# A change to a kernel

A Trainium2 kernel in raw Bass. Each change is traced through the code before it is run; then its result is given, and at the end why.

## The inputs

From the reference program:

~~~python
D_MODEL = 1024
BATCH = 1
SEQ = 256
DEPTH = 2
CHUNK = 64
GLA_HEADS = 4
GLA_DK = 64
GLA_DV = 128
GLA_RANK = 16
GLA_TAU = 16.0
RET_HEADS = 4
RET_DK = 128
RET_DV = 128
ROPE_BASE = 10000.0
D_FF = 2816
N_EXPERTS = 8
TOP_K = 2
D_FF_EXPERT = 1408
EPS = 1e-6
GLA_QK = GLA_HEADS * GLA_DK
GLA_V = GLA_HEADS * GLA_DV
RET_QK = RET_HEADS * RET_DK
RET_V = RET_HEADS * RET_DV
MIX_WIDTH = GLA_V + RET_V
IN_SPLITS = (GLA_QK, GLA_QK, GLA_V, GLA_V, GLA_RANK, RET_QK, RET_QK, RET_V, RET_V)
IN_WIDTH = sum(IN_SPLITS)
N_DENSE = (DEPTH + 1) // 2
N_MOE = DEPTH // 2
F32 = jnp.float32
CTX_LEN = 256
GRID_W = 64
MLA_HEADS = 8
QK_NOPE_DIM = 64
QK_ROPE_DIM = 32
QK_HEAD_DIM = QK_NOPE_DIM + QK_ROPE_DIM
V_HEAD_DIM = 64
Q_LORA_RANK = 256
KV_LORA_RANK = 128
MLA_OUT = MLA_HEADS * V_HEAD_DIM
CONV_DIM = 512
CONV_K = 3
D_IN = Q_LORA_RANK + KV_LORA_RANK + QK_ROPE_DIM + 3 * CONV_DIM
KV_COL_START = Q_LORA_RANK
KV_COL_END = Q_LORA_RANK + KV_LORA_RANK + QK_ROPE_DIM
N_MOD = 9
def setup_inputs(seed=0):
    out = dict(first_inputs(seed))
    for name, value in second_inputs(seed + 1).items():
        if name != "x":
            out[name + "_2"] = value
    return out
def setup_inputs(seed=0):
    import zlib
    import numpy as np
    out = dict(_drawn_inputs(seed))
    spreads = {}
    factors = {'norm_mix_g': 3.209,
     'norm_ffn_g': 2.944,
     'gla_b_alpha': 4.683,
     'gla_norm_g': 8.0,
     'ret_gn_g': 4.386,
     'ret_gn_b': 4.281,
     'ctx_2': 3.833,
     'b_ada_2': 3.21,
     'q_norm_w_2': 8.0,
     'kv_norm_w_2': 8.0}
    for name, (base, spread) in spreads.items():
        noise = np.random.default_rng([zlib.crc32(name.encode()), seed]).standard_normal(out[name].shape)
        drawn = base * np.exp(spread * noise) if base else spread * noise
        out[name] = __import__('jax').numpy.asarray(drawn.astype(out[name].dtype))
    for name, factor in factors.items():
        out[name] = (out[name] * factor).astype(out[name].dtype)
    return out
~~~

## The kernel

This version passes the check below. Parts that the changes do not touch are left out, as marked.

~~~python
import math
from contextlib import ExitStack
import numpy as np
import concourse.bass as bass
from concourse import mybir
F32 = mybir.dt.float32
F32R = mybir.dt.float32r
I32 = mybir.dt.int32
U32 = mybir.dt.uint32
ALU = mybir.AluOpType
ACT = mybir.ActivationFunctionType
AX = mybir.AxisListType
P = 128
D = 1024
KT = D // P
SEQ = 256
# ... lines 17 to 26 left out
FFN_GROUP = 1408
GT = FFN_GROUP // P
D_FF = 2816
EXPERTS = 8
# ... lines 31 to 45 left out
for _n, _w in TABLES:
# ... lines 47 to 81 left out
    return np.concatenate([t[n] for n, _ in TABLES], axis=1).astype(np.float32)
# ... lines 83 to 86 left out
COL = {}
_at = 0
for _n, _w in VECTORS:
    COL[_n] = _at
# ... lines 91 to 93 left out
def program(nc, a, out):
    ctx = ExitStack()
    with ctx:
        arena_start = -(-nc.sbuf_base // 32) * 32
        arena_words = (nc.sbuf_top - arena_start) // 4 // 8 * 8
        ctx.enter_context(nc.sbuf_tensor("arena", [P, arena_words], F32))
        used = [0]
        def at(name, words, shape, dt=F32, where=None):
            if where is None:
                where = used[0]
                used[0] += -(-words // 8) * 8
                assert used[0] <= arena_words, (name, used[0], arena_words)
            return nc.alloc_sbuf_tensor_at(name, shape, dt, offset=arena_start + 4 * where), where
        X, _ = at("residual", 4096, [P, KT, 512])
        RING, ring_at = at("ring", 2048, [P, 4, 512])
        HN, hn_at = at("hn_split", 8192, [P, 8192], F32R)
        G, g_at = at("hidden_split", 2 * GT * 512, [P, 2 * GT * 512], F32R)
# ... lines 111 to 116 stand in the diff
        MOD1, _ = at("mod_first", 96, [P, 96])
        MOD2, _ = at("mod_second", 288, [P, 144, 2])
        COND1, _ = at("cond_first", 8, [P, KT])
        COND2, _ = at("cond_second", 16, [P, KT, 2])
        TRIG, _ = at("trig", 512, [P, 2, SEQ])
        RS, _ = at("rstd", 512, [P, 512])
        AB, _ = at("norm_scale", 16, [P, KT, 2])
        HG, _ = at("half_gate", 16, [P, KT, 2])
        WAL, _ = at("w_alpha", 512, [16, DEPTH, 256])
        ROUT, _ = at("router_w", 64, [P, KT, EXPERTS])
        SMALL, _ = at("small", 96, [P, 96])
        IDX, _ = at("expert_index", 8, [P, 8], U32)
        PACK, _ = at("vector_rows", 512, [P, PACKS, P], F32, mx_at)
# ... lines 130 to 135 stand in the diff
        ANG, _ = at("angles", 768, [P, 3, SEQ], F32, mx_at + 1024)
        QT, _ = at("gla_q", 512, [P, 2, SEQ], F32, g_at)
        KG, _ = at("gla_k", 512, [P, 2, SEQ], F32, g_at + 512)
        VG, _ = at("gla_v", 1024, [P, 2, 512], F32, g_at + 1024)
        RG_G, _ = at("gla_gate", 1024, [P, 4, SEQ], F32, g_at + 2048)
        RQ, _ = at("ret_q", 1024, [P, 4, SEQ], F32, g_at + 3072)
        RK, _ = at("ret_k", 1024, [P, 4, SEQ], F32, g_at + 4096)
        RV, _ = at("ret_v", 1024, [P, 2, 512], F32, g_at + 5120)
        RG_R, _ = at("ret_gate", 1024, [P, 4, SEQ], F32, g_at + 6144)
        GA, _ = at("gla_rank", 256, [16, SEQ], F32, g_at + 7168)
        GD, _ = at("gla_decay", 3584, [P, 7, 512], F32, g_at + 7424)
        QF, _ = at("gla_products", 2048, [P, 4, 512], F32, hn_at + 2048)
        KD, _ = at("gla_key_decayed", 1024, [P, 2, 512], F32, hn_at + 6144)
        SG, _ = at("gla_state", 768, [P, 3, 2, P], F32, hn_at + 7168)
        SC, _ = at("gla_scores", 1024, [P, 8, P], F32, mx_at)
        KR, _ = at("ret_key_rows", 1024, [P, 2, 4, P], F32, mx_at + 1024)
        QD, _ = at("ret_q_decayed", 1024, [P, 4, SEQ], F32, g_at)
        SR, _ = at("ret_scores", 1024, [P, 2, 4, P], F32, g_at + 7424)
        OG, _ = at("gla_out", 1024, [P, 4, SEQ], F32, g_at + 8448)
        OR, _ = at("ret_out", 1024, [P, 4, SEQ], F32, g_at + 9472)
        SR2, _ = at("ret_state", 1536, [P, 3, 4, P], F32, hn_at + 2048)
        SQO, _ = at("out_squares", 1024, [P, 1024], F32, ring_at)
        RTO, _ = at("out_rstd", 1024, [P, 1024], F32, ring_at + 1024)
        GATES, _ = at("expert_gates", 2048, [P, EXPERTS, SEQ], F32, mx_at)
        GB, _ = at("conv_gate_b", 2048, [P, 4, 512], F32, g_at)
        GC, _ = at("conv_gate_c", 2048, [P, 4, 512], F32, g_at + 2048)
        UP, _ = at("conv_in", 2064, [P, 4, 2, 258], F32, g_at + 4096)
        CQ, _ = at("latents", 1536, [P, 3, 512], F32, g_at + 6160)
        CNQ, _ = at("q_latent_split", 2048, [P, 2, 2, 512], F32R, ring_at)
        CNK, _ = at("kv_latent_split", 1024, [P, 2, 512], F32R, g_at + 10240)
        KPE, _ = at("rope_key", 512, [QK, 512], F32, mx_at)
        CY, _ = at("conv_out", 1024, [P, 2, 512], F32, mx_at + 512)
        RS2, _ = at("rstd_kv", 512, [P, 512], F32, mx_at + 1536)
        QH, _ = at("mla_q", 4096, [QK, 8, 512], F32, g_at)
        KH, _ = at("mla_k", 4096, [QK, 8, 512], F32, g_at + 4096)
        VH, _ = at("mla_v", 2048, [P, 4, 512], F32, g_at + 8192)
        PR, _ = at("mla_probs", 1024, [P, 2, 512], F32, g_at + 10240)
        PT, _ = at("mla_probs_t", 1024, [P, 2, 4, P], F32, mx_at + 512)
        PICK, _ = at("pick", 1024, [EXPERTS, EXPERTS, P], F32, g_at)
        XT, _ = at("final_rows", 2048, [P, 2, D], F32, g_at)
        XF, _ = at("final_columns", 2048, [P, KT, SEQ], F32, g_at + 2048)
        PS = [ctx.enter_context(nc.psum_tensor(f"bank{i}", [P, 512], F32)) for i in range(8)]
        def sem(name):
            return ctx.enter_context(nc.semaphore(name))
        start_loaded = sem("start_loaded")
        tokens_loaded = sem("tokens_loaded")
        small_loaded = sem("small_loaded")
        pick_loaded = sem("pick_loaded")
        raw_full = [sem(f"raw_full{i}") for i in range(3)]
# ... lines 185 to 190 stand in the diff
        unit_done = sem("unit_done")
        drained = [sem(f"drained{i}") for i in range(4)]
        x_updated = sem("x_updated")
        gated = sem("gated")
        mod_ready = sem("mod_ready")
        square_ready = sem("square_ready")
        square_summed = sem("square_summed")
        root_ready = sem("root_ready")
        scaled = sem("scaled")
        h_ready = sem("h_ready")
        h_high = sem("h_high")
        h_split = sem("h_split")
        silu_ready = sem("silu_ready")
        g_high = sem("g_high")
        g_split = sem("g_split")
        vector_steps = sem("vector_steps")
        scalar_steps = sem("scalar_steps")
        turned = sem("turned")
        turned_out = sem("turned_out")
        turned_out_cols = sem("turned_out_cols")
        cond_ready = sem("cond_ready")
        angle_ready = sem("angle_ready")
        trig_ready = sem("trig_ready")
# ... lines 214 to 227 left out
        S = stage
        def kcols(w, c0, n):
            return w.rearrange("(k p) n -> p k n", p=P)[:, :, c0:c0 + n]
# ... lines 231 to 247 left out
        for layer in range(DEPTH):
# ... lines 249 to 260 left out
        for layer in range(DEPTH):
# ... lines 262 to 281 left out
        def ffn_weights(name):
            i = int(name[-1])
            if name == "ffn1.1":
# ... lines 285 to 287 left out
            if name == "ffn1.0":
                gate, upw, dn = a["ffn_w1"][0], a["ffn_w3"][0], a["ffn_w2"][0]
            else:
                x = "1" if name.startswith("ffna") else "2"
                both = a[f"w_ffn{x}_in_2"][i]
# ... lines 293 to 313 stand in the diff
            return WS[:, s, part, 0:kts * n].rearrange("p (k n) -> p k n", k=kts)
        def hn(part, T):
            return HN[:, part * 4096:part * 4096 + KT * T].rearrange("p (k t) -> p k t", k=KT)
        def gs(part, T):
            return G[:, part * GT * T:(part + 1) * GT * T].rearrange("p (k t) -> p k t", k=GT)
        def tab(name, rows=P):
            c, w = TABLE_AT[name]
            return TAB[0:rows, c:c + w]
# ... lines 322 to 324 left out
        for layer in range(DEPTH):
            ORDER += [f"in1.{layer}", f"out1.{layer}", f"ffn1.{layer}"]
        for layer in range(DEPTH):
# ... lines 328 to 330 left out
        for name in ORDER:
            XU[name] = _x
            if name in FFN:
                turns, T, _ = FFN[name]
# ... lines 335 to 357 left out
        blk = ctx.enter_context(nc.Block())
        @blk.sync
        def _(sp):
# ... lines 361 to 365 left out
            def load_block(n):
                w, c0, cols, kts = blocks[n]
                if n >= 3:
                    sp.wait_ge(split_both, last_unit[n - 3] + 1)
                dst, src = raw_block(n % 3, kts, cols), w.rearrange("(k p) n -> p k n", p=P)[:, :, c0:c0 + cols]
# ... lines 371 to 380 left out
            def load_ffn(name):
                turns = FFN[name][0]
                u0, n0 = PH[name]
                gate, up, down = ffn_weights(name)
                with sp.Fori(0, turns) as g:
                    for p in range(15):
                        s = (n0 + p) % 3
                        sp.wait_ge(split_both, g * 30 + (u0 + 2 * (p - 2)))
                        dst = RAW[:, s, :].rearrange("p (k n) -> p k n", n=256)
# ... lines 390 to 427 left out
        def _(pe):
            mm = pe.matmul
# ... lines 430 to 434 left out
            def unit(u, slot, ps, x_parts, kts=KT, n=P, wait_k=None, g=None):
# ... lines 436 to 452 left out
            def ada_product(place, weights, cond, bank=4):
                for k in range(KT):
                    x = mm(PS[bank][:, place], weights[:, k, :], cond[:, k, :], start=k == 0, stop=k == KT - 1)
                x.then_inc(ada_done, 1)
# ... lines 457 to 466 stand in the diff
                for k in range(KT):
                    pe.wait_ge(square_ready, 8 * n + k + 1)
                    mm(PS[5][:, 0:T], tab("ones"), RING[:, k % 4, 0:T], start=k == 0, stop=k == KT - 1)\
# ... lines 470 to 475 left out
            def ffn(name):
                turns, T, n_ada = FFN[name]
# ... lines 478 to 481 left out
                with pe.Fori(0, turns) as g:
                    for p in range(30):
                        u, slot = g * 30 + (u0 + p), (u0 + p) % 3
                        if p < 2 * GT:
                            pe.wait_ge(drained[p % 2], g * GT + (dr[p % 2] + p // 2))
                            unit(u, slot, PS[p % 2][:, 0:T], (hn(0, T), hn(1, T)))
                        else:
                            m = p - 2 * GT
                            if name == "ffn1.1":
                                pe.wait_ge(gated, g * 8 + (4 + m - 1))
                            else:
# ... lines 493 to 508 stand in the diff
                for m in range(KT):
# ... lines 510 to 512 left out
            for i in range(PACKS):
                n = min(P, N_COLS - i * P)
                x = pe.transpose(PS[0][:, i * P:i * P + n], PACK[0:n, i, :], tab("ident")[0:n, 0:n])
            x.then_inc(S["first_turned"], 1)
            pe.wait_ge(S["positions_float"], 1)
            mm(PS[1][:, 0:SEQ], tab("ones")[0:1, :], POSF[:, :], start=True, stop=True).then_inc(S["positions_spread"], 1)
# ... lines 519 to 527 left out
            pe.wait_ge(S["cond_made"], 3)
            for layer in range(DEPTH):
# ... lines 530 to 573 left out
                def outputs(ready, place, scores, values, query, state, signal):
                    pe.wait_ge(*ready)
                    for h in range(HEADS):
                        for t in range(2):
                            b, c0 = PS[place(h)[0]], place(h)[1] + t * P
# ... lines 579 to 629 left out
                extra = {5: alpha, 12: gla_scores, 14: gla_updates, 16: gla_outputs,
# ... lines 631 to 633 left out
                for i in range(29):
# ... lines 635 to 638 left out
                    slot, u = (u0 + i) % 3, u0 + i
                    ps = PS[i % 2]
                    if 5 <= i <= 8 or 21 <= i <= 24:
                        unit_rows(u, slot, ps, T)
                    else:
# ... lines 644 to 652 stand in the diff
                ret_updates()
                ret_outputs()
# ... lines 655 to 682 left out
            for layer in range(DEPTH):
# ... lines 684 to 754 left out
                steps, first = att_steps(layer), att_first(layer)
# ... lines 756 to 797 left out
        def _(act):
            steps = [0]
            def link(i):
                i.then_inc(scalar_steps, 1)
                steps[0] += 1
                act.wait_ge(scalar_steps, steps[0])
            def split(u, slot, raw, full, used):
# ... lines 805 to 809 left out
                act.activation(split_view(slot, 0, kts, n), raw, ACT.Copy).then_inc(split_high, 1)
            next_split = [0]
            def ahead(u, limit):
                while next_split[0] <= u + 2 and next_split[0] < limit:
                    v = next_split[0]
                    b, c0, n, kts, cols = units[v]
                    split(v, v % 3, raw_block(b % 3, kts, cols)[:, :, c0:c0 + n],
                          (raw_full[b % 3], 32 * (b // 3 + 1)), v - 2 if v >= 3 else None)
                    next_split[0] += 1
            def ahead_loop(g, name, p):
                u0, n0 = PH[name]
                b, half = p // 2, p % 2
                kts = KT if p % 30 < 2 * GT else GT
# ... lines 823 to 833 stand in the diff
                for k in range(KT):
                    if k == 0:
# ... lines 836 to 841 left out
                act.activation(RS[:, 0:T], PS[5][:, 0:T], ACT.Sqrt, bias=tab("eps"), scale=1.0 / D).then_inc(root_ready, 1)
# ... lines 843 to 847 left out
            def ffn(name):
                turns, T, n_ada = FFN[name]
                u0, n0 = PH[name]
                dr, gh = DR[name], GH_AT[name]
                last = name == "ffnb.1"
                if not last:
                    ahead(u0 - 1, u0 + 2)
                with act.Fori(0, turns) as g:
                    for p in range(30):
                        if not last:
                            ahead_loop(g, name, p + 2)
                        elif p == 0:
                            for q in (0, 1, 2):
# ... lines 861 to 868 stand in the diff
                            act.wait_ge(drained[1], g * GT + (dr[1] + f))
                            act.activation(RING[:, 0, 0:T], PS[0][:, 0:T], ACT.Silu).then_inc(drained[0], 1)
# ... lines 871 to 876 stand in the diff
                u0, u1 = PH[name][0], ends[name][0]
                for u in range(u0, u1):
                    ahead(u, u1 + (0 if name == "out2.1" else 2))
            act.wait_ge(S["first_turned"], 1)
            act.wait_ge(turned_out_cols, 1)
# ... lines 882 to 890 stand in the diff
                if layer == 0:
                    act.wait_ge(mod_ready, 1)
# ... lines 893 to 897 left out
                def gate_log():
                    act.wait_ge(S["gate_abs"], layer + 1)
                    link(act.activation(GD[:, 6, :], GD[:, 5, :], ACT.Exp, scale=-1.0))
                    act.activation(GD[:, 6, :], GD[:, 6, :], ACT.Ln, bias=tab("ones")[:, 0:1]).then_inc(S["gate_log"], 1)
                def decay_exp():
                    act.wait_ge(S["decay_made"], layer + 1)
                    for dst, src, s in ((0, 3, 1.0), (1, 3, -1.0), (2, 5, 1.0)):
                        act.activation(GD[:, dst, :], GD[:, src, :], ACT.Exp, scale=s / TAU).then_inc(S["decay_exp"], 1)
                def gla_keys():
# ... lines 907 to 913 left out
                def roots(ready, signal):
                    act.wait_ge(*ready)
                    for j in range(2):
# ... lines 917 to 929 stand in the diff
                    if 5 <= i <= 8:
# ... lines 931 to 946 left out
                for t in range(2):
                    for h in range(HEADS):
                        act.activation(KR[:, t, h, :], PS[5 + t][:, h * P:(h + 1) * P], ACT.Copy,
                                       scale=tab("ret_key")[:, h:h + 1]).then_inc(S["ret_keys_copied"], 1)
# ... lines 951 to 971 left out
            for layer in range(DEPTH):
# ... lines 973 to 982 left out
                for i in range(16):
                    ahead(u0 + i, 10 ** 9)
                    if i < 3 or 4 <= i < 12:
                        act.wait_ge(unit_done, u0 + i + 1)
                        if i < 3:
                            Tu = Tq if i < 2 else T
                            dst = CQ[:, i, 0:Tu]
                        else:
                            Tu = Tq
                            dst = (GB if i < 8 else GC)[:, i % 4, 0:Tu]
# ... lines 993 to 1004 left out
                    if i == 8:
                        for j, Tu in ((0, Tq), (1, Tq), (2, T)):
                            act.wait_ge(S["latent_scaled"], 3 * layer + j + 1)
                            dst = CNQ[:, 0, j, 0:Tu] if j < 2 else CNK[:, 0, :]
# ... lines 1009 to 1028 left out
                steps_, first = att_steps(layer), att_first(layer)
                per = len(steps_) // MLA_HEADS
                for n in range(len(steps_) + 2):
                    if n < len(steps_):
                        w = 512 - steps_[n][2] * P
                        act.wait_ge(S["att_negmax"], first + n + 1)
                        if first + n >= 2:
                            act.wait_ge(S["att_turned"], first + n - 1)
                        act.activation(PR[:, n % 2, 0:w], PS[2 + n % 2][:, 0:w], ACT.Exp, bias=SMALL[:, 2 + n % 2:3 + n % 2],
                                       scale=ATTN_SCALE, accum_out=SMALL[:, 4 + n % 2:5 + n % 2]).then_inc(S["att_exp"], 1)
                    if 1 <= n <= len(steps_):
                        w = 512 - steps_[n - 1][2] * P
                        act.wait_ge(S["att_turned"], first + n)
                        if first + n - 1 >= 2:
                            act.wait_ge(S["att_done"], first + n - 2)
                        act.activation(PT[:, (n - 1) % 2, 0:w // P, :].rearrange("p a b -> p (a b)"),
                                       PS[5 + (n - 1) % 2][:, 0:w], ACT.Copy).then_inc(S["att_copied"], 1)
                    if n >= 2 and (n - 1) % (2 * per) == 0:
                        j = (n - 1) // (2 * per) - 1
                        act.wait_ge(S["att_done"], first + n - 1)
                        act.activation(hn(0, Tq)[:, j, :], PS[j % 2][:, 0:Tq], ACT.Copy).then_inc(S["att_high"], 1)
                out_phase(f"out2.{layer}")
                norm(Tq, XU[f"ffnb.{layer}"])
                norm_high(Tq)
                ffn(f"ffnb.{layer}")
            norm(SEQ, XU_END)
            for k in range(KT):
# ... lines 1056 to 1061 stand in the diff
            steps = [0]
            def link(i):
                i.then_inc(vector_steps, 1)
                steps[0] += 1
                dve.wait_ge(vector_steps, steps[0])
            def split(slot, raw, high):
                dve.wait_ge(split_high, high)
                kts, n = raw.shape[1], raw.shape[2]
                tt(split_view(slot, 1, kts, n), raw, split_view(slot, 0, kts, n).bitcast(F32), ALU.subtract)\
                    .then_inc(split_both, 1)
            next_split = [0]
            def ahead(u, limit):
                while next_split[0] <= u + 2 and next_split[0] < limit:
                    v = next_split[0]
                    b, c0, n, kts, cols = units[v]
# ... lines 1077 to 1084 left out
            roots_, mods, scaled_, highs = [0], [0], [0], [0]
            def norm(T, scale, shift, final=None):
# ... lines 1087 to 1089 left out
                for k in range(KT + 2):
                    if k < KT:
                        if k >= 4 and final is None:
                            dve.wait_ge(h_split, highs[0] - 1)
                        tt(RING[:, k % 4, 0:T], X[:, k, 0:T], RS[:, 0:T], ALU.mult).then_inc(scaled, 1)
                        scaled_[0] += 1
                    if 1 <= k <= KT:
                        j = k - 1
                        dve.wait_ge(scaled, scaled_[0] - (1 if k < KT else 0))
                        for s in range(T // 256):
                            c = slice(s * 256, s * 256 + 256)
                            src = RING[:, j % 4, c]
                            if final is None:
                                ts(src, src, scale(j, s), shift(j, s), ALU.mult, ALU.add).then_inc(h_ready, 1)
                            else:
                                ts(final[0][:, j, 0:SEQ], src, scale(j, s), None, ALU.mult).then_inc(final[1], 1)
                    if k >= 2 and final is None:
# ... lines 1107 to 1109 left out
                        tt(hn(1, T)[:, j, :], RING[:, j % 4, 0:T], hn(0, T)[:, j, :].bitcast(F32), ALU.subtract)\
# ... lines 1111 to 1113 left out
            def residual(m, s, ps, gate, prev=None):
                if prev is not None:
# ... lines 1116 to 1121 stand in the diff
                seg = T // 256
                dr, gh, x0 = DR[name], GH_AT[name], XU[name]
                moe = name == "ffn1.1"
                last = name == "ffnb.1"
                if not last:
                    ahead(u0 - 1, u0 + 2)
                with dve.Fori(0, turns) as g:
                    for p in range(30):
                        f = p // 2
                        if p < 2 * GT and p % 2:
                            dve.wait_ge(unit_done, g * 30 + (u0 + p + 1))
                            dve.wait_ge(drained[0], g * GT + (dr[0] + f + 1))
                            if f:
                                dve.wait_ge(g_split, g * GT + (gh + f))
# ... lines 1136 to 1143 left out
                        if p < 2 * GT and p % 2:
                            dve.wait_ge(g_high, g * GT + (gh + f + 1))
                            tt(gs(1, T)[:, f, :], RING[:, 1, 0:T], gs(0, T)[:, f, :].bitcast(F32), ALU.subtract)\
                                .then_inc(g_split, 1)
                        if p >= 2 * GT:
# ... lines 1149 to 1156 left out
                                residual(m, 0, tmp, gate(m, 0), g * 8 + (x0 + m - KT + 1))
                            else:
# ... lines 1159 to 1175 stand in the diff
            def out_phase(name, T, gate):
                u0, u1 = PH[name][0], ends[name][0]
# ... lines 1178 to 1188 left out
            dve.tensor_copy(COLS[:, 0:N_COLS], PS[0][:, 0:N_COLS]).then_inc(turned_out_cols, 1)
            for k in range(KT):
# ... lines 1191 to 1216 stand in the diff
                T = SEQ
                mod = lambda chunk, k=None, layer=layer: (
                    MOD1[:, layer * 48 + chunk * 8 + k:layer * 48 + chunk * 8 + k + 1] if k is not None else
                    MOD1[:, layer * 48 + chunk * 8:layer * 48 + chunk * 8 + 8])
                scale_columns(mod(1), col("norm_mix_g", 8 * layer, 8), 0)
# ... lines 1222 to 1227 stand in the diff
                u0, _ = PH[name]
                dr = DR[name]
                def posted(i):
                    dve.wait_ge(drained[i % 2], dr[i % 2] + i // 2 + 1)
                def gate_abs():
# ... lines 1233 to 1238 left out
                    stt(GD[:, 5, :], GD[:, 4, :], -1.0, GD[:, 4, :], ALU.mult, ALU.max).then_inc(S["gate_abs"], 1)
                def decay():
                    link(ts(GD[:, 4, :], GD[:, 4, :], 0.0, None, ALU.min))
                    dve.wait_ge(S["gate_log"], layer + 1)
# ... lines 1243 to 1245 left out
                    tt(GD[:, 5, :].rearrange("p (c t) -> p c t", t=CHUNK), b[:, :, CHUNK - 1:CHUNK].broadcast_to([P, 8, CHUNK]),
                       b, ALU.subtract).then_inc(S["decay_made"], 1)
                def gla_products():
                    dve.wait_ge(S["decay_exp"], 3 * (layer + 1))
# ... lines 1250 to 1309 left out
                extra = {6: gate_abs, 8: decay, 10: gla_products, 13: gla_select, 15: gla_states, 20: gla_scale,
                         21: lambda: rope(RQ, 2, (S["rope_q_turned"], layer + 1), S["rope_q_made"]),
                         23: lambda: rope(RK, 5, (S["rope_k_turned"], layer + 1), S["rope_k_made"])}
                for i in range(29):
                    ahead(u0 + i, 10 ** 9)
                    ps = PS[i % 2]
                    dst = None
                    if i < 2:
                        dst = QT[:, i, :]
                    elif i < 4:
                        dst = KG[:, i - 2, :]
                    elif i == 4:
                        dst = GA[:, :]
                    elif 13 <= i <= 16:
                        dst = RQ[:, i - 13, :]
                    elif 17 <= i <= 20:
                        dst = RK[:, i - 17, :]
                    if dst is not None:
                        dve.wait_ge(unit_done, u0 + i + 1)
                        src = ps[0:16, 0:SEQ] if i == 4 else ps[:, 0:SEQ]
# ... lines 1330 to 1335 stand in the diff
                dve.wait_ge(S["gla_high"], layer + 1)
                tt(hn(1, T)[:, 0:4, :], OG[:, :, :], hn(0, T)[:, 0:4, :].bitcast(F32), ALU.subtract).then_inc(S["mixed"], 1)
                dve.wait_ge(S["ret_scores_ready"], layer + 1)
                dec = tab("ret_decay").rearrange("p (h t) -> p h t", h=HEADS)
# ... lines 1340 to 1342 left out
                qdec = tab("ret_query").rearrange("p (h t) -> p h t", h=HEADS)
# ... lines 1344 to 1380 left out
                if layer == 1:
                    for t in range(2):
# ... lines 1383 to 1387 left out
                        tt(SMALL[:, 40 + t:41 + t], SMALL[:, 9:10], SMALL[:, 8:9], ALU.subtract).then_inc(S["router_gap"], 1)
# ... lines 1389 to 1394 left out
                        link(ts(SMALL[:, 64:72], tab("iota"), SMALL[:, 17:18], SMALL[:, 26:27], ALU.is_equal, ALU.mult))
                        link(ts(gates, tab("iota"), SMALL[:, 16:17], SMALL[:, 25:26], ALU.is_equal, ALU.mult))
                        tt(gates, gates, SMALL[:, 64:72], ALU.add).then_inc(S["router_gates"], 1)
                    dve.wait_ge(S["gates_turned"], 1)
                    dve.tensor_copy(RS[0:EXPERTS, 0:SEQ], PS[7][0:EXPERTS, 0:SEQ]).then_inc(S["gates_copied"], 1)
                    for j in range(4):
                        dve.wait_ge(S["gates_spread"], j + 1)
                        dve.tensor_copy(GATES[:, 2 * j:2 * j + 2, :].rearrange("p a b -> p (a b)"),
# ... lines 1403 to 1409 stand in the diff
                T = 512
                Tq = 512 if layer == 0 else SEQ
                def mod(chunk, k, s, layer=layer):
                    i = layer * 72 + chunk * 8 + k
                    return MOD2[:, i, s:s + 1]
                def columns(chunk, seg, half):
                    i = layer * 72 + chunk * 8
                    for s in range(seg):
                        scale_columns(MOD2[:, i + 8:i + 16, s], col("norm_w_2", layer * 24 + (chunk // 3) * 8, 8), s)
# ... lines 1419 to 1504 left out
                steps_, first = att_steps(layer), att_first(layer)
# ... lines 1506 to 1548 left out
~~~

## The check

Each version is built for the chip and then run in the instruction-level simulator with its race detector on. The run must end, and the outputs must be finite and agree with the reference within bounds. A version can fail by a data race, a semaphore race, a deadlock, NaN or inf, wrong values, a read of memory that it has not written, or a refusal by the build. The simulator fills memory that was never written with NaN and refuses most reads of bytes that still belong to an earlier tile.

## Change 1, to the kernel above

~~~diff
--- before.py
+++ after.py
@@ -111,6 +111,7 @@
         RAW, _ = at("weights_raw", 3 * 2816, [P, 3, 2816])
         WS, ws_at = at("weights_split", 6 * FFN_GROUP, [P, 3, 2, FFN_GROUP], F32R)
         AW, aw_at = at("ada_weights", 3 * 1024, [P, 3, KT, P])
+        ACC, _ = at("ada_sums", 512, [P, 2, 2, P])
         TAB, _ = at("tables", TABLE_W, [P, TABLE_W])
         MX, mx_at = at("mix_extra", 2048, [P, 2048])
         COLS, _ = at("vector_columns", PACKS * P, [P, PACKS * P])
@@ -130,6 +131,7 @@
         AF = [at(f"ada_first{i}", KT * D, [P, KT, D], F32, w)[0] for i, w in enumerate((hn_at, ws_at, g_at))]
         TOKX, _ = at("token_rows", 2048, [P, 2, D], F32, g_at + KT * D)
         TOKC, _ = at("context_rows", 2048, [P, 2, D], F32, aw_at)
+        ACCF, _ = at("ada_first_sums", 1024, [P, 2, 512], F32, g_at + 2 * GT * 512 - 1024)
         AW2, _ = at("ada_weights_more", 3 * 1024, [P, 3, KT, P], F32, g_at + 2 * GT * 256)
         POSI, _ = at("positions", 256, [1, SEQ], I32, mx_at + 512)
         POSF, _ = at("positions_float", 256, [1, SEQ], F32, mx_at + 768)
@@ -185,6 +187,8 @@
         ada_full = [sem(f"ada_full{i}") for i in range(6)]
         ada_first = [sem(f"ada_first{i}") for i in range(6)]
         out_stored = sem("out_stored")
+        ada_steps = sem("ada_steps")
+        ada_steps_ctx = sem("ada_steps_ctx")
         ada_done = sem("ada_done")
         split_high = sem("split_high")
         split_both = sem("split_both")
@@ -293,21 +297,41 @@
                 gate, upw, dn = both[:, 0:D_FF], both[:, D_FF:2 * D_FF], a[f"w_ffn{x}_out_2"][i]
             up = lambda w: w.rearrange("(k p) (g n) -> g p k n", p=P, n=FFN_GROUP)
             return up(gate), up(upw), dn.rearrange("(g k p) n -> g p k n", p=P, k=GT)
-        FFN = {"ffn1.0": (2, 256, 24), "ffn1.1": (EXPERTS, 256, 18), "ffna.0": (2, 512, 0), "ffnb.0": (2, 512, 0),
-               "ffna.1": (2, 512, 0), "ffnb.1": (2, 256, 0)}
-        ADA_AT = {"first": 0, "in1.0": 24, "ffn1.0": 48, "ffn1.1": 96}
-        ADA_LEAD, ADA_LEAD_IN = 3, 2
-        def ada_slot(i):
-            if i < 48:
-                return i % 3, AW[:, i % 3, :, :], (i - 24) // 3 + 1
-            s = i % 6
-            return s, (AW[:, s, :, :] if s < 3 else AW2[:, s - 3, :, :]), (i - 48) // 6 + 1 + (8 if s < 3 else 0)
-        def ada_turn(name, g, j):
-            if name == "ffn1.0":
-                v = a["ada_w"][1].rearrange("(k p) (g n) -> g p k n", p=P, n=24 * P)
-                return v[g][:, :, j * P:(j + 1) * P]
-            v = a["w_ada_2"][j // 9].rearrange("(k p) (g n) -> g p k n", p=P, n=9 * P)
-            return v[g][:, :, (j % 9) * P:(j % 9 + 1) * P]
+        FFN = {"ffn1.0": (2, 256, 24), "ffn1.1": (EXPERTS, 256, 3), "ffna.0": (2, 512, 24), "ffnb.0": (2, 512, 12),
+               "ffna.1": (2, 512, 24), "ffnb.1": (2, 256, 0)}
+        class AdaTurns:
+            def __init__(self, name, steps, tiles, rounds, mods, first):
+                self.name, (turns, T, self.n) = name, FFN[name]
+                self.conds = 1 if name == "ffn1.0" else 2
+                self.ring = 6 if name == "ffn1.0" else 3
+                self.steps, self.tiles, self.rounds, self.mods, self.first = steps, tiles, list(rounds), mods, first
+                self.load_at = [8 * j for j in range(3)] if self.n == 3 else list(range(self.n))
+                self.use_at = [x + (4 if self.n == 3 or self.ring == 6 else 2) for x in self.load_at]
+                w, c0 = (a["ada_w"][1], 0) if name == "ffn1.0" else (a["w_ada_2"][first // 72], first % 72 * P)
+                self.view = w[:, c0:c0 + turns * self.n * P].rearrange("(k p) (g n) -> g p k n", p=P, g=turns)
+            def slot(self, j):
+                s = j % self.ring
+                return s, (AW[:, s, :, :] if s < 3 else AW2[:, s - 3, :, :])
+            def loads(self, g, j):
+                s = j % self.ring
+                return g * (16 * self.n // self.ring) + 16 * (self.rounds[s] + j // self.ring + 1)
+            def summed(self, g, j, extra=0):
+                return g * (8 * self.n) + (self.steps + 8 * (j + 1) + extra)
+            def summed_ctx(self, g, j, extra=0):
+                return g * (8 * self.n) + (8 * self.first + 8 * (j + 1) + extra)
+            def done(self, g, j):
+                return g * self.n + (self.tiles + j + 1)
+        ADA, _steps, _tiles, _rounds, _mods, _first = {}, 48, 48, [8, 8, 8, 0, 0, 0], 3, 0
+        for _n, (_turns, _t, _per) in FFN.items():
+            if _per:
+                x = ADA[_n] = AdaTurns(_n, _steps, _tiles, _rounds, _mods, _first)
+                _steps += 8 * _turns * _per
+                _tiles += _turns * _per
+                _mods += _turns
+                _first += 0 if _n == "ffn1.0" else _turns * _per
+                for s in range(x.ring):
+                    _rounds[s] += _turns * _per // x.ring
+        ADA_LEAD_IN = 2
         def raw_block(s, kts, n):
             return RAW[:, s, 0:kts * n].rearrange("p (k n) -> p k n", k=kts)
         def split_view(s, part, kts, n):
@@ -457,10 +481,12 @@
             cond1 = COND1[:, :].unsqueeze(2)
             def ada_chunk(c):
                 for j in range(KT):
+                    h = 2 * c + j // 4
                     if j % 4 == 0:
-                        pe.wait_ge(ada_first[2 * c + j // 4], 16)
+                        pe.wait_ge(ada_steps, 8 * (h + 1))
                     i = c * KT + j
-                    ada_product(slice(i, i + 1), AF[c][:, :, j * P:(j + 1) * P], cond1, 4 if c < 2 else 7)
+                    mm(PS[4 if c < 2 else 7][:, i:i + 1], ACCF[:, h % 2, (j % 4) * P:(j % 4 + 1) * P], tab("ones")[:, 0:1],
+                       start=True, stop=True).then_inc(ada_done, 1)
             norms = [0]
             def norm(T):
                 n = norms[0]
@@ -493,16 +519,18 @@
                                 pe.wait_ge(x_updated, g * (8 * seg) + (xu + seg * (m - 1)))
                             wk = (lambda k: (g_split, g * GT + (gh + k + 1))) if m == 0 else None
                             unit(u, slot, PS[2 + m % 2][:, 0:T], (gs(0, T), gs(1, T)), GT, P, wk)
-                        j = p - ADA_LEAD
-                        if 0 <= j < n_ada:
-                            if j == 0:
-                                pe.wait_ge(mod_ready, g + 3 if name == "ffn1.0" else g * 2 + 5)
-                            s, w, n = ada_slot(ADA_AT[name] + j)
-                            pe.wait_ge(ada_full[s], g * (16 * n_ada // 6) + 16 * n)
-                            if name == "ffn1.0":
-                                ada_product(slice(j, j + 1), w, cond1)
-                            else:
-                                ada_product(slice(2 * j, 2 * j + 2), w, COND2[:, :, :])
+                        for j in range(n_ada):
+                            if p == ADA[name].use_at[j] + 1:
+                                x = ADA[name]
+                                if j == 0:
+                                    pe.wait_ge(mod_ready, g + x.mods)
+                                pe.wait_ge(ada_steps, x.summed(g, j))
+                                if x.conds == 2:
+                                    pe.wait_ge(ada_steps_ctx, x.summed_ctx(g, j))
+                                for c in range(x.conds):
+                                    i = mm(PS[4][:, x.conds * j + c:x.conds * j + c + 1], ACC[:, j % 2, c, :],
+                                           tab("ones")[:, 0:1], start=True, stop=True)
+                                i.then_inc(ada_done, 1)
             def out_phase(name, T):
                 u0, _ = PH[name]
                 seg = T // 256
@@ -644,9 +672,8 @@
                         unit(u, slot, ps[:, 0:T], (hn(0, T), hn(1, T)), wait_k=wk if i == 0 else None)
                     j = i - ADA_LEAD_IN
                     if layer == 0 and 0 <= j < 24:
-                        s, w, n = ada_slot(24 + j)
-                        pe.wait_ge(ada_full[s], 16 * n)
-                        ada_product(slice(24 + j, 25 + j), w, cond1)
+                        pe.wait_ge(ada_full[j % 3], 16 * (j // 3 + 1))
+                        ada_product(slice(24 + j, 25 + j), AW[:, j % 3, :, :], cond1)
                     if i in extra:
                         extra[i]()
                 ret_scores()
@@ -823,11 +850,6 @@
                 raw = RAW[:, (n0 + b) % 3, 0:kts * 256].rearrange("p (k n) -> p k n", n=256)[:, :, half * P:(half + 1) * P]
                 split(None, (u0 + p) % 3, raw, (raw_full[(n0 + b) % 3], g * 160 + 32 * ((n0 + b) // 3 + 1)),
                       g * 30 + (u0 + p - 2))
-            def load_ada(i, view, slots, before=0):
-                if i >= 24 + slots:
-                    act.wait_ge(ada_done, before + (i - slots + 1))
-                s, w, _ = ada_slot(i)
-                act.dma_start(w, view).then_inc(ada_full[s], 16)
             sq = [0]
             norms = [0]
             def norm(T, count, D_=D):
@@ -861,8 +883,6 @@
                                 ahead_loop(g, name, q)
                         elif p + 2 < 30:
                             ahead_loop(g, name, p + 2)
-                        if p < n_ada:
-                            load_ada(ADA_AT[name] + p, ada_turn(name, g, p), 6, g * n_ada)
                         f = p // 2
                         if p < 2 * GT and p % 2 == 0:
                             act.wait_ge(unit_done, g * 30 + (u0 + p + 1))
@@ -871,6 +891,14 @@
                         elif p < 2 * GT:
                             act.wait_ge(drained[1], g * GT + (dr[1] + f + 1))
                             act.activation(gs(0, T)[:, f, :], RING[:, 1, 0:T], ACT.Copy).then_inc(g_high, 1)
+                        for j in range(n_ada):
+                            if p == ADA[name].load_at[j]:
+                                x = ADA[name]
+                                act.wait_ge(ada_steps, x.summed(g, j - x.ring))
+                                if x.conds == 2 and x.first:
+                                    act.wait_ge(ada_steps_ctx, x.summed_ctx(g, j - x.ring))
+                                s, w = x.slot(j)
+                                act.dma_start(w, x.view[g][:, :, j * P:(j + 1) * P]).then_inc(ada_full[s], 16)
                 if not last:
                     next_split[0] = ends[name][0] + 2
             def out_phase(name):
@@ -882,9 +910,6 @@
             act.activation(COND1[:, :], col("c", 0, KT), ACT.Silu).then_inc(S["cond_made"], 1)
             act.activation(COND2[:, :, 0], col("c_2", 0, KT), ACT.Silu).then_inc(S["cond_made"], 1)
             act.activation(COND2[:, :, 1], col("c_ctx_2", 0, KT), ACT.Silu).then_inc(S["cond_made"], 1)
-            act.wait_ge(S["angles_made"], 1)
-            for i in range(2):
-                act.activation(TRIG[:, i, :], ANG[:, 1 + i, :], ACT.Sin).then_inc(trig_ready, 1)
             for layer in range(DEPTH):
                 T = SEQ
                 norm(T, XU[f"in1.{layer}"])
@@ -917,13 +942,20 @@
                         x = act.activation(RTO[:, j * 512:(j + 1) * 512], PS[5 + j][:, :], ACT.Sqrt, bias=tab("eps"),
                                            scale=1.0 / P)
                     x.then_inc(signal, 1)
-                extra = {7: gate_log, 9: decay_exp, 13: gla_keys,
+                def trig():
+                    if layer == 0:
+                        act.wait_ge(S["angles_made"], 1)
+                        for i in range(2):
+                            act.activation(TRIG[:, i, :], ANG[:, 1 + i, :], ACT.Sin).then_inc(trig_ready, 1)
+                extra = {4: trig, 7: gate_log, 9: decay_exp, 13: gla_keys,
                          17: lambda: squares_of_banks((S["gla_outputs"], layer + 1), S["gla_squares"]),
                          19: lambda: roots((S["gla_sums"], layer + 1), S["gla_roots"])}
                 for i in range(29):
                     ahead(u0 + i, 10 ** 9)
                     if layer == 0 and i < 24:
-                        load_ada(24 + i, kcols(a["ada_w"][0], (24 + i) * P, P), 3)
+                        if i >= 3:
+                            act.wait_ge(ada_done, 24 + i - 2)
+                        act.dma_start(AW[:, i % 3, :, :], kcols(a["ada_w"][0], (24 + i) * P, P)).then_inc(ada_full[i % 3], 16)
                     ps = PS[i % 2]
                     rows = ps[:, 0:SEQ].rearrange("p (t n) -> p t n", t=2)
                     what = None
@@ -1056,6 +1088,25 @@
                 act.wait_ge(turned, KT + k + 1)
                 act.activation(XT[:, :, k * P:(k + 1) * P], PS[2 + k % 2][:, 0:SEQ].rearrange("p (t n) -> p t n", t=2),
                                ACT.Copy).then_inc(turned_out, 1)
+        @blk.gpsimd
+        def _(pool):
+            pool.wait_ge(S["cond_made"], 3)
+            for name, x in ADA.items():
+                if x.conds == 1:
+                    continue
+                with pool.Fori(0, FFN[name][0]) as g:
+                    for j in range(x.n):
+                        pool.wait_ge(ada_full[x.slot(j)[0]], x.loads(g, j))
+                        pool.wait_ge(ada_done, x.done(g, j - (1 if x.n % 2 else 2)))
+                        w, acc = x.slot(j)[1], ACC[:, j % 2, 1, :]
+                        for k in range(KT):
+                            cond = COND2[:, k, 1:2]
+                            if k == 0:
+                                i = pool.tensor_scalar(acc, w[:, 0, :], cond, None, ALU.mult)
+                            else:
+                                pool.wait_ge(ada_steps_ctx, x.summed_ctx(g, j - 1, k))
+                                i = pool.scalar_tensor_tensor(acc, w[:, k, :], cond, acc, ALU.mult, ALU.add)
+                            i.then_inc(ada_steps_ctx, 1)
         @blk.vector
         def _(dve):
             tt, ts, stt = dve.tensor_tensor, dve.tensor_scalar, dve.scalar_tensor_tensor
@@ -1116,6 +1167,18 @@
                     dve.wait_ge(x_updated, prev)
                 c = slice(s * 256, s * 256 + 256)
                 stt(X[:, m, c], ps, gate, X[:, m, c], ALU.mult, ALU.add).then_inc(x_updated, 1)
+            def ada_sum(g, x, j):
+                dve.wait_ge(ada_full[x.slot(j)[0]], x.loads(g, j))
+                dve.wait_ge(ada_done, x.done(g, j - (1 if x.n % 2 else 2)))
+                w, acc = x.slot(j)[1], ACC[:, j % 2, 0, :]
+                for k in range(KT):
+                    cond = COND1[:, k:k + 1] if x.conds == 1 else COND2[:, k, 0:1]
+                    if k == 0:
+                        i = ts(acc, w[:, 0, :], cond, None, ALU.mult)
+                    else:
+                        dve.wait_ge(ada_steps, x.summed(g, j - 1, k))
+                        i = stt(acc, w[:, k, :], cond, acc, ALU.mult, ALU.add)
+                    i.then_inc(ada_steps, 1)
             def ffn(name, gate):
                 turns, T, n_ada = FFN[name]
                 u0, n0 = PH[name]
@@ -1159,17 +1222,22 @@
                                 for s in range(seg):
                                     residual(m, s, src[:, s * 256:s * 256 + 256], gate(m, s),
                                              g * (8 * seg) + (x0 + m * seg + s - KT * seg + 1))
-                        if n_ada and p == n_ada + ADA_LEAD + 2:
-                            dve.wait_ge(ada_done, g * n_ada + (ADA_AT[name] + n_ada))
+                        for j in range(n_ada):
+                            if p == ADA[name].use_at[j]:
+                                ada_sum(g, ADA[name], j)
+                        if n_ada and p == ADA[name].use_at[-1] + 2:
+                            x = ADA[name]
+                            dve.wait_ge(ada_done, x.done(g, n_ada - 1))
                             if name == "ffn1.0":
                                 tt(MOD1[:, bass.ds(g * 24 + 48, 24)], PS[4][:, 0:24],
                                    COLS[:, bass.ds(g * 24 + (COL["ada_b"] + 48), 24)], ALU.add).then_inc(mod_ready, 1)
                             else:
-                                for l in range(2):
-                                    bias = COLS[:, bass.ds(g * 9 + (COL["b_ada_2"] + 72 * l), 9)]
-                                    tt(MOD2[:, bass.ds(g * 9 + 72 * l, 9), :],
-                                       PS[4][:, 18 * l:18 * l + 18].rearrange("p (a b) -> p a b", b=2),
-                                       bias.unsqueeze(2).broadcast_to([P, 9, 2]), ALU.add).then_inc(mod_ready, 1)
+                                bias = COLS[:, bass.ds(g * n_ada + (COL["b_ada_2"] + x.first), n_ada)]
+                                tt(MOD2[:, bass.ds(g * n_ada + x.first, n_ada), :],
+                                   PS[4][:, 0:2 * n_ada].rearrange("p (a b) -> p a b", b=2),
+                                   bias.unsqueeze(2).broadcast_to([P, n_ada, 2]), ALU.add).then_inc(mod_ready, 1)
+                if n_ada:
+                    dve.wait_ge(mod_ready, ADA[name].mods + turns)
                 if not last:
                     next_split[0] = ends[name][0] + 2
                 dve.wait_ge(x_updated, x0 + turns * KT * seg)
@@ -1191,26 +1259,45 @@
                 dve.wait_ge(turned, k + 1)
                 dve.tensor_copy(X[:, k, :], PS[(2, 3, 5, 6)[k % 4]][:, :]).then_inc(x_updated, 1)
             dve.wait_ge(S["positions_spread"], 1)
-            link(ts(ANG[:, 0, :], PS[1][:, 0:SEQ], tab("inv_freq"), None, ALU.mult))
-            TURN, MAGIC, LIMIT = 2 * math.pi, 1.5 * 2 ** 23, 3.1415925
-            C1 = 6.28125
-            C2 = float(np.float32(round((TURN - C1) * 2 ** 20) / 2 ** 20))
-            C3 = TURN - C1 - C2
-            for i, quarter in ((1, 0.25), (2, 0.0)):
-                turns_, rest = ANG[:, i, :], RS[:, 0:SEQ]
-                link(ts(turns_, ANG[:, 0, :], 1.0 / TURN, quarter, ALU.mult, ALU.add))
-                link(ts(turns_, turns_, MAGIC, MAGIC, ALU.add, ALU.subtract))
-                link(stt(rest, turns_, -C1, ANG[:, 0, :], ALU.mult, ALU.add))
-                link(stt(rest, turns_, -C2, rest, ALU.mult, ALU.add))
-                link(stt(rest, turns_, -C3, rest, ALU.mult, ALU.add))
-                if quarter:
-                    link(ts(rest, rest, math.pi / 2, None, ALU.add))
-                link(ts(turns_, rest, LIMIT, -LIMIT, ALU.min, ALU.max))
-            dve.sem_inc(S["angles_made"], 1)
+            ts(ANG[:, 0, :], PS[1][:, 0:SEQ], tab("inv_freq"), None, ALU.mult).then_inc(vector_steps, 1)
+            steps[0] += 1
+            def first_ada(c):
+                for h in (2 * c, 2 * c + 1):
+                    dve.wait_ge(ada_first[h], 16)
+                    if h >= 2:
+                        dve.wait_ge(ada_done, 4 * (h - 1))
+                    acc = ACCF[:, h % 2, :]
+                    for k in range(KT):
+                        w = AF[c][:, k, (h % 2) * 512:(h % 2 + 1) * 512]
+                        if k == 0:
+                            i = ts(acc, w, COND1[:, 0:1], None, ALU.mult)
+                        else:
+                            dve.wait_ge(ada_steps, 8 * h + k)
+                            i = stt(acc, w, COND1[:, k:k + 1], acc, ALU.mult, ALU.add)
+                        i.then_inc(ada_steps, 1)
+            dve.wait_ge(S["cond_made"], 3)
+            first_ada(0)
+            first_ada(1)
             dve.wait_ge(turned_out_cols, 1)
             dve.wait_ge(ada_done, 16)
             tt(MOD1[:, 0:16], PS[4][:, 0:16], col("ada_b", 0, 16), ALU.add).then_inc(mod_ready, 1)
             dve.wait_ge(mod_ready, 1)
+            def angles():
+                TURN, MAGIC, LIMIT = 2 * math.pi, 1.5 * 2 ** 23, 3.1415925
+                C1 = 6.28125
+                C2 = float(np.float32(round((TURN - C1) * 2 ** 20) / 2 ** 20))
+                C3 = TURN - C1 - C2
+                for i, quarter in ((1, 0.25), (2, 0.0)):
+                    turns_, rest = ANG[:, i, :], TRIG[:, 0, :]
+                    link(ts(turns_, ANG[:, 0, :], 1.0 / TURN, quarter, ALU.mult, ALU.add))
+                    link(ts(turns_, turns_, MAGIC, MAGIC, ALU.add, ALU.subtract))
+                    link(stt(rest, turns_, -C1, ANG[:, 0, :], ALU.mult, ALU.add))
+                    link(stt(rest, turns_, -C2, rest, ALU.mult, ALU.add))
+                    link(stt(rest, turns_, -C3, rest, ALU.mult, ALU.add))
+                    if quarter:
+                        link(ts(rest, rest, math.pi / 2, None, ALU.add))
+                    link(ts(turns_, rest, LIMIT, -LIMIT, ALU.min, ALU.max))
+                dve.sem_inc(S["angles_made"], 1)
             def scale_columns(scale, gain, j):
                 link(stt(AB[:, :, j], scale, 1.0, gain, ALU.add, ALU.mult))
             for layer in range(DEPTH):
@@ -1222,6 +1309,7 @@
                 ahead(PH[f"in1.{layer}"][0] - 1, 10 ** 9)
                 norm(T, lambda k, s: AB[:, k, 0:1], lambda k, s: mod(0, k))
                 if layer == 0:
+                    first_ada(2)
                     dve.wait_ge(ada_done, 24)
                     tt(MOD1[:, 16:24], PS[7][:, 16:24], col("ada_b", 16, 8), ALU.add).then_inc(mod_ready, 1)
                 name = f"in1.{layer}"
@@ -1330,6 +1418,8 @@
                         dve.tensor_copy(dst, src).then_inc(drained[i % 2], 1)
                     if i in extra:
                         extra[i]()
+                    if layer == 0 and i == 2:
+                        angles()
                 if layer == 0:
                     dve.wait_ge(ada_done, 48)
                     tt(MOD1[:, 24:48], PS[4][:, 24:48], col("ada_b", 24, 24), ALU.add).then_inc(mod_ready, 1)
@@ -1403,7 +1493,6 @@
                                         PS[(2, 3, 5, 6)[j]][:, :]).then_inc(gated, 1)
                     dve.wait_ge(gated, 4)
                 ffn(f"ffn1.{layer}", lambda m, s: mod(5, m))
-                dve.wait_ge(mod_ready, 5 if layer == 0 else 21)
             norm(SEQ, lambda k, s: col("final_g", k), None, (X, x_updated))
             dve.wait_ge(x_updated, XU["ffna.0"])
             for layer in range(DEPTH):
~~~

### Trace

1. The diff, in order.
 - Tensors: ACC, 512 words after AW; ACCF, 1024 words at `g_at + 2 * GT * 512 - 1024`.
 - Semaphores `ada_steps` and `ada_steps_ctx`.
 - Tables: `AdaTurns` replaces `ada_slot`/`ada_turn`, with new per-phase tile counts.
 - PE: `ada_chunk` and the `ffn` ada part become N=1 products of ACC/ACCF with ones, into PS[4]/PS[7].
 - ACT: `load_ada` is removed, loads move later in the body, and Sin moves to i=4.
 - Pool: a new block sums the context condition.
 - DVE: `ada_sum`, `first_ada`, `angles` at i==2, new MOD2 slices, and a `mod_ready` wait inside `ffn`.

2. Overlays. AF[2] covers g 0..8192, TOKX 8192..10240, and ACCF 11264-1024 = 10240..11264, so they are disjoint. OR covers 9472..10496 and overlaps ACCF, but it is a late in1.0 output. DVE has passed `wait_ge(ada_done, 24)` by then, after the last ACCF read. ACC has its own words, each written at k=0 before k=1 reads it. Growth is 2 KiB; TAB's width is left out, so no total can be formed.

3. `first_ada`. Half h writes ACCF[h%2] and waits `ada_done >= 4*(h-1)`: h=2 needs 4, h=5 needs 16, exactly the readers of half h-2. Links wait 8h+k (h=0: 1..7; h=5: 41..47). PE waits 8(h+1), up to 48. AF[0] and AF[1] are released by `mod_ready` 1, which follows ada_done 16 and hence steps 32.

4. Can `first_ada(2)` deadlock, standing after DVE's `norm`? PE's chunk 2 needs steps 40, and DVE's norm needs PE's sums. The place where PE calls `ada_chunk(2)` is left out. The old DVE also waited for ada_done 24 only after its norm, which fits either order. No printed line shows a cycle.

5. Counts at phase starts (steps, tiles, mods, first).
 - ffn1.0: 48, 48, 3, 0.
 - ffn1.1: 432, 96, 5, 0.
 - ffna.0: 624, 120, 13, 24.
 - ffnb.0: 1008, 168, 15, 72.
 - ffna.1: 1200, 192, 17, 96.

 The actual ada_done before ffn1.0 is 24+24 = 48, and mod_ready is 3. Tiles 0..23, 24..71, 72..95 and 96..143 cover both layers once. `first % 72 * P` gives columns 0, 24P, 0 and 24P, which agree with `MOD2[g*n+first]`. Each set is finished one phase before its chunk is needed: chunks 0-2 in ffn1.1, 3-8 in ffna.0, and likewise for layer 1.

6. Load counts. Slots 0..2 have 8 rounds from in1.0. ffn1.0 j=0 waits 16*9 = 144; slot 3 waits 16. At g=1 64 is added. ffn1.1 waits 16*17 = 272, plus 16 a turn. ffna.0 starts at rounds 24 with 128 a turn, and ffnb.0 adds 64 a turn. All match the loads issued, one in flight per slot.

7. Slot reuse. ffn1.0 g=1 j=0 waits 240+8*(-5) = 200, the last step of g=0 j=18, same slot. For g=0 the bound is weak (8..48), but ACT has passed the ffn1.0 norm, behind DVE's ada_done 48. ffna.0 j=0 waits 624-16 = 608 and ctx 192-16 = 176, the end of ffn1.1's last j=0 tile.

8. The guard `x.conds == 2 and x.first` drops the Pool wait throughout ffn1.1, including g>=1. Can a reload overwrite AW[0] while Pool reads it? PE at p=5 waits `ada_steps_ctx` for tile 0 before it issues unit 6. ACT waits `unit_done` for p=20 of that turn before reaching the next turn's p=0. Tile 1 (PE p=13) and tile 2 (PE p=21, reload at p=16 of the next turn) are behind the same chain. The omission is closed by unit_done.

9. ACC reuse. With n even, DVE and Pool wait for tile j-2. With n=3, turns go 0,1,0,0,1,0 and the wait is for j-1. Entering ffna.0, j=0 waits only 119, while tile 120, the last, used ACC[0]. DVE waited for all through `mod_ready`. Pool first waits on ada_full, whose DMA ACT issues after the ffna.0 norm, behind DVE's residual and mod waits. Ordered.

10. Progress. In ffna, load j is at ACT p=j, sum at DVE p=j+2, product at PE p=j+3. ACT at p=j waits for DVE p=j-1; DVE at p waits for PE p-1, whose tile was summed at DVE p-2. Pool is paced by loads and PE. The finish is at p=27 (ffna), 15 (ffnb.0), 22 (ffn1.1) and 29 (ffn1.0), each after PE's last product at 26, 14, 21 and 28. No cycle.

11. PS[4]. PE waits `mod_ready >= g + x.mods` at j==0, after DVE's read of the previous turn. Single closed groups use disjoint columns, with nothing accumulated across them, so the zero-region rule in the Trainium skill's PSUM page does no harm.

12. Angles. The first `ts` is no longer waited for at once. `scale_columns` links on vector_steps >= 2 before the norm, so ANG[:,0] has landed and PS[1] is free before unit 1. Scratch moves from RS, live in the norm, to TRIG[:,0], which ACT overwrites only after `angles_made`. ANG is at mx 1024..1792; KR is filled only after ACT's loop over i. ACT's wait at i=4 needs DVE only at i=2, which needs splits ACT gave by then. The rope at i=21 comes later.

13. Pool operands are all SBUF fp32, no PSUM, with `cond_made` 3 awaited. The skill's GPSIMD page says successive Pool instructions are no barrier between cores; each k from 1 on waits on the previous increment (8*first+8j+k at g=0). The Trainium skill does not say whether `scalar_tensor_tensor` is refused there; ordinary elementwise work is allowed.

14. Values: ACC[p,n] = sum over k of w[p,k,n]*cond[p,k], and the product with ones sums p. This is the same projection, with context at c=1 as in `COND2[:,:,1]`.

15. The riskiest access is the ffn1.1 reload of AW beside Pool's read; it is closed by PE's `pe.wait_ge(ada_steps_ctx, ...)` followed by unit_done at ACT. What remains is the unseen place of `ada_chunk(2)` and Pool's instruction legality. The forecast is a pass.

Verdict before the run: it passes the check (chance of passing: 77 in 100).

### Result

The version was refused by the build.

~~~text
ValueError: I-17178: Engine Pool is invalid for TensorScalarPtr instruction. Must be DVE. A scalar_tensor_tensor runs only on the Vector engine (DVE), and the compiler refuses the program. Use nc.vector.scalar_tensor_tensor
  line 1635, in kernel: program(nc, a, out)
  line 1091, in program: @blk.gpsimd
  line 1108, in _: i = pool.scalar_tensor_tensor(acc, w[:, k, :], cond, acc, ALU.mult, ALU.add)
~~~

## Trying a fix

The message refuses `pool.scalar_tensor_tensor(acc, w[:, k, :], cond, acc, ALU.mult, ALU.add)` at line 1108: it lowers to TensorScalarPtr, which Pool may not run. Step 13 left this legality open. The change's new gpsimd block set it off. The k=0 `pool.tensor_scalar` stands before that line and was not refused. The context sum can stay on Pool as a product followed by `tensor_tensor`. That needs a scratch tile and a wait between the two instructions. The other half of `ACC[:, :, 1, :]` can serve without adding arena words, provided Pool waits for PE's product of tile j-1, since PE reads that half. Each tile then increments `ada_steps_ctx` 1 + 2*7 = 15 times, so `summed_ctx` must count by 15. DVE's two `stt` sums are legal.

~~~diff
--- before.py
+++ after.py
@@ -319,5 +319,5 @@
                 return g * (8 * self.n) + (self.steps + 8 * (j + 1) + extra)
             def summed_ctx(self, g, j, extra=0):
-                return g * (8 * self.n) + (8 * self.first + 8 * (j + 1) + extra)
+                return g * (15 * self.n) + (15 * self.first + 15 * (j + 1) + extra)
             def done(self, g, j):
                 return g * self.n + (self.tiles + j + 1)
@@ -1098,6 +1098,6 @@
                     for j in range(x.n):
                         pool.wait_ge(ada_full[x.slot(j)[0]], x.loads(g, j))
-                        pool.wait_ge(ada_done, x.done(g, j - (1 if x.n % 2 else 2)))
-                        w, acc = x.slot(j)[1], ACC[:, j % 2, 1, :]
+                        pool.wait_ge(ada_done, x.done(g, j - 1))
+                        w, acc, part = x.slot(j)[1], ACC[:, j % 2, 1, :], ACC[:, (j + 1) % 2, 1, :]
                         for k in range(KT):
                             cond = COND2[:, k, 1:2]
@@ -1105,6 +1105,8 @@
                                 i = pool.tensor_scalar(acc, w[:, 0, :], cond, None, ALU.mult)
                             else:
-                                pool.wait_ge(ada_steps_ctx, x.summed_ctx(g, j - 1, k))
-                                i = pool.scalar_tensor_tensor(acc, w[:, k, :], cond, acc, ALU.mult, ALU.add)
+                                pool.wait_ge(ada_steps_ctx, x.summed_ctx(g, j - 1, 2 * k - 1))
+                                pool.tensor_scalar(part, w[:, k, :], cond, None, ALU.mult).then_inc(ada_steps_ctx, 1)
+                                pool.wait_ge(ada_steps_ctx, x.summed_ctx(g, j - 1, 2 * k))
+                                i = pool.tensor_tensor(acc, acc, part, ALU.add)
                             i.then_inc(ada_steps_ctx, 1)
         @blk.vector
~~~

Pool now uses only `tensor_scalar` and `tensor_tensor`. Waits 2k-1 and 2k order each product and add, and the tile ends at 15, the count that PE and ACT now await. Waiting for tile j-1 frees both context halves and closes no cycle, because PE's product of j-1 needs nothing of tile j. The remaining risks are a later refusal of Pool's pointer scalar, and a fault elsewhere in change 1 that the build error hid, such as the unseen place of `ada_chunk(2)`. Chance of passing: 70 in 100.

The patched version passed the check.

The run confirms that the Pool sum builds and that the whole patched version passes the check; it was not run on a chip. The patch cures the fault: the context sum stays on Pool, in forms the build accepts there. It gives up an overlap in `ffna.0`, `ffnb.0` and `ffna.1`, where Pool could start tile j before PE's product of tile j-1. `ffn1.1`, with three tiles, already waited for that. The three hunks were tested only together.

## Why change 1 failed

The rule that decides the case comes from the message: a `scalar_tensor_tensor` belongs on the Vector engine alone. It concerns the instruction's form, so SBUF fp32 operands and correct waits cannot satisfy it, and the build stops while it traces the Pool body. Before the change the printed code issued this form only through `dve`, as `stt`, and the diff adds the `@blk.gpsimd` block.

On a chip. The build refuses this version, so no program exists and nothing reaches a chip.

The trace in hindsight. Step 13 went wrong. It checked memory and dtype ("all SBUF fp32, no PSUM"), left open whether `scalar_tensor_tensor` is refused on Pool, and let "ordinary elementwise work is allowed" stand for an answer. That let a multiply-add with a pointer scalar pass as ordinary work, on no support. Step 15 named "Pool's instruction legality" as open and still forecast a pass.

The printed code gave ground for the doubt: no printed Pool line in the kernel before the change issues the call.

The counts in steps 5 and 7 recompute correctly, among them 48, 432, 624, 1008 and 1200 for the starts, and 608 and 176 for the slot waits. They concern a program that was never built. In the patched version the starts of `ada_steps` stay, while the context counts go by 15 a tile, so that 176 becomes 330. The pass shows no second fault in the patched version, and the k=0 `pool.tensor_scalar` was accepted as it stood. It does not test Pool's original wait for tile j-2, which step 9 argued and the patch replaced.

To carry over. When a change moves a computation to Pool, check each instruction form for that engine as well as its operands' memory; by this message `scalar_tensor_tensor` is legal only on the Vector engine, while the patched version's `tensor_scalar` multiply and `tensor_tensor` add are accepted on Pool.
